# A change to a kernel

A Trainium2 kernel in Tile for eight cores. Each change is traced through the code before it is run; then its result is given, and at the end why.

## The inputs

From the reference program:

~~~python
D_MODEL = 1024
BATCH = 1
SEQ = 512
DEPTH = 1
GRID_W = 64
HEAD_DIM = 64
A_HEADS = D_MODEL // (2 * HEAD_DIM)
A_KV_HEADS = A_HEADS // 4
A_WINDOW = 128
A_BLOCK = 128
B_HEADS = D_MODEL // (2 * HEAD_DIM)
B_KH_MAX = 8
B_KW = 16
D_FF = 4 * D_MODEL
EPS = 1e-6
A_WIDTH = A_HEADS * HEAD_DIM
A_KV_WIDTH = A_KV_HEADS * HEAD_DIM
B_WIDTH = B_HEADS * HEAD_DIM
IN_WIDTH = A_WIDTH + 2 * A_KV_WIDTH + 3 * B_WIDTH + 2 * D_MODEL
DEPTH_2 = 2
N_HEADS = D_MODEL // 128
QK_NOPE_DIM = 64
QK_ROPE_DIM = 32
QK_HEAD_DIM = QK_NOPE_DIM + QK_ROPE_DIM
V_HEAD_DIM = 64
ATTN_WIDTH = N_HEADS * V_HEAD_DIM
Q_LORA_RANK = D_MODEL // 4
KV_LORA_RANK = D_MODEL // 4
ROPE_THETA = 10000.0
Q_BLOCK = 128
FOURIER_WIDTH = D_MODEL // 2
FOURIER_GROUP_DIM = 128
N_FOURIER_GROUPS = FOURIER_WIDTH // FOURIER_GROUP_DIM
N_BRANCHES = 2
NORM_EPS = 1e-6
IN_WIDTH_2 = (Q_LORA_RANK + KV_LORA_RANK + QK_ROPE_DIM + ATTN_WIDTH
            + 2 * FOURIER_WIDTH + N_BRANCHES * D_MODEL)
def setup_float32(seed=0):
    out = dict(first_inputs(seed))
    for name, value in second_inputs(seed + 1).items():
        if name != "x":
            out[name + "_2"] = value
    return out
def setup_float32(seed=0):
    import zlib
    import numpy as np
    out = dict(_drawn_inputs(seed))
    spreads = {}
    factors = {'norm_mix': 8.0,
     'b_gate': 8.0,
     'sink': 8.0,
     'rpb': 6.852,
     'norm_mlp': 3.139,
     'norm_final': 2.822,
     'norm_g_2': 4.31,
     'q_latent_g_2': 8.0,
     'kv_latent_g_2': 8.0,
     'w_uq_2': 3.374,
     'q_head_g_2': 8.0,
     'k_head_g_2': 8.0,
     'b_merge_2': 8.0}
    for name, (base, spread) in spreads.items():
        noise = np.random.default_rng([zlib.crc32(name.encode()), seed]).standard_normal(out[name].shape)
        drawn = base * np.exp(spread * noise) if base else spread * noise
        out[name] = __import__('jax').numpy.asarray(drawn.astype(out[name].dtype))
    for name, factor in factors.items():
        out[name] = (out[name] * factor).astype(out[name].dtype)
    return out
def setup_inputs():
    return {k: jnp.asarray(v).astype(jnp.bfloat16) for k, v in setup_float32(0).items()}
~~~

## The kernel

This version passes the check below. Parts that the changes do not touch are left out, as marked.

~~~python
import contextlib
import numpy as np
import ml_dtypes
import concourse.bass as bass
import concourse.tile as tile
from concourse import mybir
BF = mybir.dt.bfloat16
F32 = mybir.dt.float32
F32R = mybir.dt.float32r
F16 = mybir.dt.float16
ACT = mybir.ActivationFunctionType
AL = mybir.AluOpType
X = mybir.AxisListType.X
AX = ("core_a", "core_b", "hbm")
ALL = [list(range(8))]
EPS = 1e-6
NEG = -1e30
def input_shard_spec():
    return {
        "sink": (None, AX),
        "rpb": (None, AX, None, None),
        "w_up": (None, None, AX),
        "w_down": (None, AX, None),
    }
# ... lines 25 to 84 left out
DBG = None
def kernel(tc, ins, outs):
    nc = tc.nc
    V, S, G, T = nc.vector, nc.scalar, nc.gpsimd, nc.tensor
    D = nc.sync
    pid = nc.sync.partition_id()
    tab = {k: nc.inline_tensor(v, name="tab_" + k) for k, v in _tables().items()}
    ET = mybir.EngineType
    DVE_, ACT_, PE_, POOL_ = ET.DVE, ET.Activation, ET.PE, ET.Pool
    SYNC = mybir.DependencyInfo(mybir.DependencyClass.Sync, mybir.DependencyReason.DATA)
    def dbg(name, ap):
        if DBG is not None and name in DBG:
            d = nc.dram_tensor("dbg_" + name, list(ap.shape), ap.dtype)
            D.dma_start(out=d[:], in_=ap)
    def after(inst, dep):
        tc.add_manual_dep(inst.ins, dep.ins.name, SYNC, reason="load paced behind the exchange")
    recent = []
    def paced(out, in_, gate=None, depth=3):
        i = D.dma_start(out=out, in_=in_)
        if gate is not None:
            after(i, gate)
        if len(recent) >= depth:
            after(i, recent[-depth])
        recent.append(i)
        return i
    es = contextlib.ExitStack()
    with es:
        cp = es.enter_context(tc.sbuf_pool(name="cst", bufs=1))
        wp = es.enter_context(tc.sbuf_pool(name="wts", bufs=1))
        dp = es.enter_context(tc.tile_pool(name="drm", bufs=1, space=bass.MemoryType.DRAM))
        pp = es.enter_context(tc.tile_pool(name="psm", bufs=8, space=bass.MemoryType.PSUM))
        n_ps = [0]
        def PS(shape, dt=F32):
            n_ps[0] += 1
            return pp.tile(shape, dt, name=f"ps{n_ps[0]}", tag="ps")
        mwx = contextlib.ExitStack()
        mw = mwx.enter_context(tc.sbuf_pool(name="mlpw", bufs=1, side="right"))
# ... lines 122 to 124 left out
        lp = l0.enter_context(tc.sbuf_pool(name="l0", bufs=1))
        atp = l0.enter_context(tc.sbuf_pool(name="att0", bufs=1))
        wm = cp.tile([128, 512], BF, name="wm")
        V.memset(wm[:], 0.0)
        def warm(ap, n, cols=512):
            for _ in range(n):
                T.matmul(ap, wm[:, 0:ap.shape[0]], wm[:, 0:cols], start=True, stop=True, skip_group_check=True)
        idb = cp.tile([128, 128], BF, name="idb")
        S.dma_start(out=idb[:], in_=tab["ident"][:, :])
        xt = lp.tile([128, 4, 1024], BF, name="xt", tag="xt")
        for i in range(4):
            D.dma_start(out=xt[:, i, :], in_=ins["x"][0, 128 * i:128 * i + 128, :])
        rowA = cp.tile([8, 128], BF, name="rowA")
        S.dma_start(out=rowA[:], in_=ins["norm_mix"][0].rearrange("(a p) -> a p", p=128))
        rrow = lp.tile([1, 640], BF, name="rrow")
        V.memset(rrow[:], 0.0)
        D.dma_start(out=rrow[0:1, 48:513], in_=ins["rpb"][0].rearrange("h a b -> h (a b)"))
        W = ins["w_in"][0].rearrange("(a p) f -> p a f", p=128)
        wqk = lp.tile([128, 8, 256], BF, name="wqk", tag="Wa")
# ... lines 144 to 146 left out
        rpd = dp.tile([640], BF, name="rpd")
        D.dma_start(out=rpd[:].unsqueeze(0), in_=rrow[:])
        biasA = lp.tile([128, 384], BF, name="biasA")
        D.dma_start(out=biasA[:], in_=tab["biasA"][bass.ds(pid, 1), :, :].rearrange("o p f -> p (o f)"))
        revJ = lp.tile([128, 128], BF, name="revJ")
        D.dma_start(out=revJ[:], in_=tab["revJ"][:, :])
        m8 = lp.tile([128, 2, 64], BF, name="m8")
        D.dma_start(out=m8[:], in_=tab["m8"][:, :, :])
        HHr = lp.tile([128, 14, 64], BF, name="HHr")
# ... lines 156 to 159 left out
        sk = lp.tile([128, 1], BF, name="sk")
        D.dma_start(out=sk[:], in_=ins["sink"][0, 0:1].partition_broadcast(128))
        wv = lp.tile([128, 8, 128], BF, name="wv")
        for dst, off in ((0, (pid // 4) * 64 + 640), (64, pid * 64 + 1792)):
            D.dma_start(out=wv[:, :, dst:dst + 64], in_=W[:, :, bass.ds(off, 64)])
        wg = lp.tile([128, 8, 256], BF, name="wg")
        for dst, off in ((0, pid * 128 + 2304), (128, pid * 128 + 3328)):
            D.dma_start(out=wg[:, :, dst:dst + 128], in_=W[:, :, bass.ds(off, 128)])
        xo = lp.tile([64, 1024], BF, name="xo")
        D.dma_start(out=xo[:], in_=ins["x"][0, bass.ds(pid * 64, 64), :])
        rowB = cp.tile([50, 128], BF, name="rowB")
        G.memset(rowB[:], 0.0)
        D.dma_start(out=rowB[40:42, :], in_=ins["b_gate"][0].rearrange("(b f) -> b f", b=2)[:, bass.ds(pid * 128, 128)])
        perm = lp.tile([128, 3, 128], BF, name="perm")
        D.dma_start(out=perm[:], in_=tab["perm"][:, :, :])
        def small_rows():
            D.dma_start(out=rowB[0:8, :], in_=ins["norm_mlp"][0].rearrange("(a p) -> a p", p=128))
            D.dma_start(out=rowB[8:16, :], in_=ins["norm_final"].rearrange("(a p) -> a p", p=128))
            D.dma_start(out=rowB[16:32, :], in_=ins["norm_g_2"].rearrange("l (a p) -> (l a) p", p=128))
            D.dma_start(out=rowB[32:36, :], in_=ins["q_latent_g_2"].rearrange("l (a p) -> (l a) p", p=128))
            D.dma_start(out=rowB[36:40, :], in_=ins["kv_latent_g_2"].rearrange("l (a p) -> (l a) p", p=128))
            D.dma_start(out=rowB[42:46, :], in_=ins["b_merge_2"].rearrange("l b f -> (l b) f")[:, bass.ds(pid * 128, 128)])
            D.dma_start(out=rowB[46:48, 0:96], in_=ins["q_head_g_2"][:, :])
            D.dma_start(out=rowB[48:50, 0:96], in_=ins["k_head_g_2"][:, :])
        small_rows()
        idf = cp.tile([128, 128], F32, name="idf")
        V.tensor_copy(idf[:], idb[:])
        onef = cp.tile([128, 128], F32, name="onef")
        G.memset(onef[:], 1.0)
        oneb = cp.tile([128, 2], BF, name="oneb")
        G.memset(oneb[:], 1.0)
        oner = cp.tile([128, 2], F32R, name="oner")
        V.tensor_copy(oner[:], onef[:, 0:2])
        mh = cp.tile([128, 8], F32, name="mh")
        G.memset(mh[:], -0.5)
        sel = cp.tile([128, 3, 64], F32, name="sel")
        G.memset(sel[:], 0.0)
        G.memset(sel[:, 1, :], 1.0)
        idh = cp.tile([128, 128], F16, name="idh")
        G.tensor_copy(idh[:], idb[:])
        def rsq(out, in_):
            sh = list(out.shape[1:])
            e = mh[0:out.shape[0], 0:int(np.prod(sh))]
            if len(sh) == 2:
                e = e.rearrange("p (a b) -> p a b", a=sh[0])
            return G.tensor_tensor(out, in_, e, op=AL.pow)
        def rows_to_cols(row, n, name):
            ps = PS([128, n], BF)
            T.transpose(ps[:], row[:], idb[0:n, 0:n])
            t = cp.tile([128, n], F32, name=name)
            V.tensor_copy(t[:], ps[:])
            return t
        xT = lp.tile([128, 8, 512], BF, name="xT")
        st = lp.tile([128, 8], F32, name="st")
        junk = lp.tile([128, 1024], BF, name="junk")
        pw = PS([128, 512])
        warm(pw[:], 5)
        for i in range(4):
            if i == 2:
                gmix = rows_to_cols(rowA, 8, "gmix")
            ps = PS([128, 8, 128], BF)
            for k in range(8):
                T.transpose(ps[:, k, :], xt[:, i, 128 * k:128 * k + 128], idb[:])
            V.tensor_copy(xT[:, :, 128 * i:128 * i + 128], ps[:])
            S.activation(junk[:], xt[:, i, :], ACT.Square, accum_out=st[:, i:i + 1])
        r0 = lp.tile([128, 4], F32, name="r0")
        dg = lp.tile([128, 4, 128], F32, name="dg")
        def fold(w, n, name, off=False, pool_lo=False):
            hi = lp.tile([128, 8, n], BF, name=name + "h", tag={"wg": "Wa"}.get(name, name + "h"))
            lo = lp.tile([128, 8, n], BF, name=name + "l", tag={"wg": "xt"}.get(name, name + "l"))
            def fhi(ks):
                for k in ks:
                    (G if off else V).tensor_scalar(hi[:, k, :], w[:, k, :], gmix[:, k:k + 1], None, op0=AL.mult)
            def flo(ks):
                for k in ks:
                    if pool_lo:
                        if k % 4 == 0:
                            wt = lp.tile([128, 2, n], F32, name="wt", tag="junk")
                        G.tensor_scalar(wt[:, k % 2], w[:, k, :], gmix[:, k:k + 1], None, op0=AL.mult)
                        G.tensor_tensor(lo[:, k, :], wt[:, k % 2], hi[:, k, :], op=AL.subtract)
                        continue
                    V.scalar_tensor_tensor(lo[:, k, :], w[:, k, :], gmix[:, k:k + 1], hi[:, k, :], op0=AL.mult, op1=AL.subtract)
            return (hi, lo), fhi, flo
        mvx = contextlib.ExitStack()
        mvx.enter_context(tc.manual_schedule(engines={DVE_, PE_, ACT_, POOL_}))
        wqkf, fhi, flo = fold(wqk, 256, "wqk")
        wvf, vhi, vlo = fold(wv, 128, "wv", True)
        fhi(range(4))
# ... lines 248 to 251 left out
        flo(range(2, 8))
        V.tensor_tensor(dg[:], idf[:].unsqueeze(1).broadcast_to([128, 4, 128]), r0[:].unsqueeze(2).broadcast_to([128, 4, 128]), op=AL.mult)
        q32 = atp.tile([128, 512], F32, name="q32")
        k32 = atp.tile([128, 512], F32, name="k32")
        qkp = [PS([128, 512]), PS([128, 512])]
        warm(qkp[0][:], 3)
        for kh in range(2):
            for a in range(2):
                for k in range(4 * kh, 4 * kh + 4):
                    T.matmul(qkp[a][:], wqkf[0][:, k, 128 * a:128 * a + 128], xT[:, k, :], start=k == 0, stop=False)
        for a in range(2):
            for k in range(8):
                T.matmul(qkp[a][:], wqkf[1][:, k, 128 * a:128 * a + 128], xT[:, k, :], start=False, stop=k == 7)
            if a == 0:
                ps = PS([128, 512])
                T.matmul(ps[:], onef[:], dg[:].rearrange("p a b -> p (a b)"), start=True, stop=True)
                rB = lp.tile([128, 512], F32, name="rB")
                S.copy(rB[:], ps[:])
        HH = lp.tile([128, 14, 64], BF, name="HH")
        V.tensor_tensor(HH[:], HHr[:], m8[:, 0, :].unsqueeze(1).broadcast_to([128, 14, 64]), op=AL.mult)
        V.tensor_tensor(HH[:], HH[:], m8[:, 1, :].unsqueeze(1).broadcast_to([128, 14, 64]), op=AL.add)
        skf = cp.tile([128, 2], F32, name="skf")
        V.tensor_copy(skf[:, 0:1], sk[:])
        V.tensor_scalar(skf[:, 1:2], sk[:], 8.0, None, op0=AL.mult)
        vhi(range(8))
        vlo(range(4))
        V.tensor_tensor(q32[:], qkp[0][:], rB[:], op=AL.mult)
        vlo(range(4, 6))
        V.tensor_tensor(k32[:], qkp[1][:], rB[:], op=AL.mult)
        vlo(range(6, 8))
        dbg("q32", q32[:])
        wab = {}
        wot = {}
        def load_ab(l, gate=None):
            a = ins["w_proj_a"][0] if l == 0 else ins["w_attn_proj_2"][l - 1]
            b = ins["w_proj_b"][0] if l == 0 else ins["w_fourier_proj_2"][l - 1]
            t = wp.tile([128, 8, 1024], BF, name=f"wab{l}", tag="wab")
            for s_, hf in ((a, 0), (b, 1)):
                r = s_.rearrange("(h d) f -> d h f", d=64)
                for j in range(2):
                    paced(t[64 * hf:64 * hf + 64, 4 * j:4 * j + 4, :], r[:, 4 * j:4 * j + 4, :], gate)
            wab[l] = t
        def load_out(l, gate=None):
            a = ins["w_out"][0] if l == 0 else ins["w_out_2"][l - 1]
            t = wp.tile([128, 8, 1024], BF, name=f"wout{l}", tag="wout")
            r = a.rearrange("(k p) f -> p k f", p=128)
            for j in range(4):
                paced(t[:, 2 * j:2 * j + 2, :], r[:, 2 * j:2 * j + 2, :], gate)
            wot[l] = t
        load_ab(0)
        wups = mw.tile([128, 8, 512], BF, name="wups")
        r_ = ins["w_up"][0].rearrange("(k p) f -> p k f", p=128)
        for j in range(2):
            paced(wups[:, 4 * j:4 * j + 4, :], r_[:, 4 * j:4 * j + 4, :])
        load_out(0)
        wdns = mw.tile([128, 4, 1024], BF, name="wdns")
# ... lines 308 to 310 left out
        wup = mw.tile([128, 8, 512], F32R, name="wup")
        wdn = mw.tile([128, 4, 1024], F32R, name="wdn")
        PA = atp.tile([128, 4, 384], F32, name="PA")
        PB = atp.tile([128, 4, 512], F32, name="PB")
        mx = atp.tile([128, 8], F32, name="mx")
        nb = atp.tile([128, 8], F32, name="nb")
        sm = atp.tile([128, 8], F32, name="sm")
        esk = atp.tile([128, 4], F32, name="esk")
        rc = atp.tile([128, 8], F32, name="rc")
        vr = atp.tile([128, 4, 2, 192], F32R, name="vr")
        G.tensor_copy(vr[:, :, :, 64:128], sel[:, 0, :].unsqueeze(1).unsqueeze(1).broadcast_to([128, 4, 2, 64]))
        kbs = [list(range(max(0, i - 1), min(4, i + 2))) for i in range(4)]
        def scores(i):
            n = 128 * len(kbs[i])
            k0 = 128 * kbs[i][0]
            off = k0 - 128 * (i - 1)
            pa = PS([128, 512])
            pb = PS([128, 512])
            qs = slice(128 * i, 128 * i + 128)
            T.matmul(pa[:, 0:n], q32[0:64, qs], k32[0:64, k0:k0 + n], start=True, stop=True)
            T.matmul(pb[:], q32[64:128, qs], k32[64:128, :], start=True, stop=False)
            T.matmul(pb[:], revJ[:], HH[:, 6 - 2 * i:14 - 2 * i, :], start=False, stop=True)
            V.tensor_tensor_reduce(out=PA[:, i, 0:n], in0=pa[:, 0:n], in1=biasA[:, off:off + n], scale=1.0, scalar=skf[:, 1:2],
                                   op0=AL.add, op1=AL.max, accum_out=mx[:, i:i + 1])
            V.tensor_scalar(nb[:, i:i + 1], mx[:, i:i + 1], -0.125, None, op0=AL.mult)
            V.reduce_max(mx[:, 4 + i:5 + i], pb[:], axis=X)
            V.tensor_scalar(nb[:, 4 + i:5 + i], mx[:, 4 + i:5 + i], -0.125, None, op0=AL.mult)
            S.activation(PA[:, i, 0:n], PA[:, i, 0:n], ACT.Exp, bias=nb[:, i:i + 1], scale=0.125, accum_out=sm[:, i:i + 1])
            S.activation(PB[:, i, :], pb[:], ACT.Exp, bias=nb[:, 4 + i:5 + i], scale=0.125, accum_out=sm[:, 4 + i:5 + i])
        vps = PS([128, 4, 128])
        def values(p, tiles):
            for i in tiles:
                for k in range(8):
                    T.matmul(vps[:, i, :], xT[:, k, 128 * i:128 * i + 128], wvf[p][:, k, :], start=p == 0 and i == 0 and k == 0,
                             stop=p == 1 and i == 3 and k == 7, skip_group_check=True)
        def values_out():
            for i in range(4):
                o = vr[:, i, 0, :].rearrange("p (a b) -> p a b", a=3)[:, 0:3:2, :]
                o2 = vr[:, i, 1, :].rearrange("p (a b) -> p a b", a=3)[:, 0:3:2, :]
                pv = vps[:, i, :].rearrange("p (a b) -> p a b", a=2)
                S.activation(o, pv, ACT.Copy, scale=r0[:, i:i + 1])
                V.scalar_tensor_tensor(o2, pv, r0[:, i:i + 1], o.bitcast(F32), op0=AL.mult, op1=AL.subtract)
        rsb = atp.tile([128, 2, 256], F32, name="rsb")
        y32 = atp.tile([128, 8, 64], F32, name="y32")
        ysd = l0t.tile([128, 8, 128], BF, name="ysd0")
        yrc = l0t.tile([128, 8, 128], BF, name="yrc0")
        kAs = [sorted(set(kbs[2 * p]) | set(kbs[2 * p + 1])) for p in range(2)]
        PTs, dgs = {}, {}
        def pair_t(p):
            i0, i1 = 2 * p, 2 * p + 1
            S.activation(esk[:, i0:i0 + 2], nb[:, i0:i0 + 2], ACT.Exp, bias=skf[:, 0:1])
            V.tensor_tensor(sm[:, i0:i0 + 2], sm[:, i0:i0 + 2], esk[:, i0:i0 + 2], op=AL.add)
            smv = sm[:].rearrange("p (a b) -> p a b", a=2)[:, :, i0:i0 + 2]
            rcv = rc[:].rearrange("p (a b) -> p a b", a=2)[:, :, i0:i0 + 2]
            V.reciprocal(rcv, smv)
            kA = kAs[p]
            dg2 = dgs[p] = atp.tile([128, 4, 128], F32, name="dg2", bufs=2)
            G.tensor_copy(rcp[:, p].rearrange("p (a b) -> p a b", a=2), rcv)
            G.tensor_tensor(dg2[:], idf[:].unsqueeze(1).broadcast_to([128, 4, 128]), rcp[:, p].unsqueeze(2).broadcast_to([128, 4, 128]), op=AL.mult)
            PT = PTs[p] = atp.tile([128, 7, 256], F32R, name="PT", bufs=2)
            for t0, kl, P_, isA in ((0, kA[:2], PA, True), (2, kA[2:], PA, True), (3, [0, 1], PB, False), (5, [2, 3], PB, False)):
                ps = PS([128, 2, 256])
                spans = []
                for n, kb in enumerate(kl):
                    for m, i in enumerate((i0, i1)):
                        if isA and kb not in kbs[i]:
                            continue
                        j = kbs[i].index(kb) if isA else kb
                        T.transpose(ps[:, n, 128 * m:128 * m + 128], P_[:, i, 128 * j:128 * j + 128], idf[:])
                        a = 256 * n + 128 * m
                        if spans and spans[-1][1] == a:
                            spans[-1][1] = a + 128
                        else:
                            spans.append([a, a + 128])
                for a, b in spans:
                    (V.tensor_copy if isA else S.copy)(PT[:, t0:t0 + len(kl)].rearrange("p a b -> p (a b)")[:, a:b],
                                                       ps[:].rearrange("p a b -> p (a b)")[:, a:b])
        def pair_v(p):
            i0, i1 = 2 * p, 2 * p + 1
            kA, PT, dg2 = kAs[p], PTs[p], dgs[p]
            yp_ = PS([128, 256])
            f = True
            for hl in range(2):
                full = [kb for kb in kA if kb in kbs[i0] and kb in kbs[i1]]
                part = [kb for kb in kA if kb not in full]
                for kb in full:
                    T.matmul(yp_[:], vr[:, kb, hl, 0:128], PT[:, kA.index(kb), :], start=f, stop=False, skip_group_check=True)
                    f = False
                for kb in part:
                    m = 0 if kb in kbs[i0] else 1
                    T.matmul(yp_[:, 128 * m:128 * m + 128], vr[:, kb, hl, 0:128], PT[:, kA.index(kb), 128 * m:128 * m + 128], start=False, stop=False, skip_group_check=True)
                for kb in range(4):
                    T.matmul(yp_[:], vr[:, kb, hl, 64:192], PT[:, 3 + kb, :], start=False, stop=hl == 1 and kb == 3, skip_group_check=True)
            ps = PS([128, 256])
            for a in range(2):
                T.matmul(ps[:], sel[:, 1 - a:3 - a, :].rearrange("p a b -> p (a b)"), dg2[:, 2 * a:2 * a + 2].rearrange("p a b -> p (a b)"), start=a == 0, stop=a == 1)
            S.copy(rsb[:, p], ps[:])
            ys = slice(4 * p, 4 * p + 4)
            V.tensor_tensor(y32[:, ys].rearrange("p a b -> p (a b)"), yp_[:], rsb[:, p], op=AL.mult)
            S.copy(ysd[:, ys, 0:64], y32[:, ys])
            V.tensor_tensor(ysd[:, ys, 64:128], y32[:, ys], ysd[:, ys, 0:64], op=AL.subtract)
        rcp = atp.tile([128, 2, 4], F32, name="rcp")
        wgf, ghi, glo = fold(wg, 256, "wg", True, True)
        ghi(range(8))
        values(0, (0, 1))
        scores(0)
        values(0, (2,))
        scores(1)
        values(0, (3,))
        glo(range(4))
        scores(2)
        values(1, (0, 1))
        scores(3)
        values(1, (2, 3))
# ... lines 425 to 427 left out
        glo(range(4, 8))
        for k in range(8):
            G.tensor_copy(wup[:, k, :], wups[:, k, :])
        vec = rows_to_cols(rowB, 50, "vec")
        hb = cp.tile([128, 6], F32, name="hb")
        V.tensor_scalar(hb[:], vec[:, 40:46], 0.5, None, op0=AL.mult)
        tsd = atp.tile([128, 2, 8, 64], F32, name="tsd")
        trc = l0t.tile([128, 2, 8, 64], F32, name="trc0")
        def gate0_mm(ps, g, p):
            for k in range(8):
                T.matmul(ps[:], wgf[p][:, k, 128 * g:128 * g + 128], xT[:, k, :], start=p == 0 and k == 0, stop=p == 1 and k == 7)
        def gate0(ps, g):
            gt = atp.tile([128, 512], F32, name="gt")
            V.tensor_tensor(gt[:], ps[:], rB[:], op=AL.mult)
            S.activation(tsd[:, g].rearrange("p a b -> p (a b)"), gt[:], ACT.Tanh, scale=0.5, bias=hb[:, g:g + 1])
        A2A = dict(rearrange="R p S f -> S p R f")
        AG = dict(repeat="R p f -> S p R f")
        pg = PS([128, 512])
        gate0_mm(pg, 0, 0)
        pair_v(0)
        pair_v(1)
        gate0_mm(pg, 0, 1)
        dbg("y32", y32[:])
        with tc.collective(replica_groups=ALL, shared_outs=[yrc[:], trc[:]], sems=3) as cc:
            inc = cc.remote_dma_broadcast_einops(yrc[:], ysd[:], remote_sem=cc.sems[0], **A2A)
            gate0(pg, 0)
            pg = PS([128, 512])
            vecb = cp.tile([128, 4], BF, name="vecb")
            V.tensor_copy(vecb[:], vec[:, 46:50])
            gq = cp.tile([128, 3, 2], F32, name="gq")
            ps = PS([128, 3, 2])
            for a in range(3):
                c = 0 if a == 0 else 2
                T.matmul(ps[:, a, :], perm[:, a, :], vecb[:, c:c + 2], start=True, stop=True)
            V.tensor_copy(gq[:], ps[:])
            xoT = l0t.tile([128, 8, 64], F32, name="xoT")
# ... lines 464 to 467 left out
            gate0_mm(pg, 1, 0)
            gate0_mm(pg, 1, 1)
            inc1 = cc.remote_dma_broadcast_einops(trc[:, 0], tsd[:, 0], remote_sem=cc.sems[1], **A2A)
            gate0(pg, 1)
            inc2 = cc.remote_dma_broadcast_einops(trc[:, 1], tsd[:, 1], remote_sem=cc.sems[2], **A2A)
            cc.wait_inc(cc.sems[0], inc, acquire=[yrc[:]])
            cc.wait_inc(cc.sems[1], inc1, acquire=[trc[:, 0]])
            cc.wait_inc(cc.sems[2], inc2, acquire=[trc[:, 1]])
        for k in range(4):
            for j in range(2):
                G.tensor_copy(wdn[:, k, 512 * j:512 * j + 512], wdns[:, k, 512 * j:512 * j + 512])
        mvx.close()
        l0.close()
        tp = es.enter_context(tc.sbuf_pool(name="tmp", bufs=1))
        def vb(c, n):
            return vec[:, c:c + n].unsqueeze(2).broadcast_to([128, n, 64])
        def proj(l, yr, npass, tga, tgb, w=0):
            md = []
            merged = None
            for hf in range(2):
                ya = PS([128, 4, 64])
                yb = PS([128, 4, 64])
                if hf == 0 and w:
                    warm(ya[:].rearrange("p a b -> p (a b)"), w, 256)
                    warm(yb[:].rearrange("p a b -> p (a b)"), w, 256)
# ... lines 493 to 502 left out
                ma = tp.tile([128, 4, 64], F32, name="ma", bufs=2)
                mb = tp.tile([128, 4, 64], F32, name="mb", bufs=2)
                mt = tp.tile([128, npass, 4, 64], BF if npass == 2 else F16, name=f"md{npass}", bufs=2)
# ... lines 506 to 508 left out
                if npass == 2:
                    V.tensor_tensor(ma[:], ma[:], mb[:], op=AL.add)
                    S.copy(mt[:, 0], ma[:])
                    V.tensor_tensor(mt[:, 1], ma[:], mt[:, 0], op=AL.subtract)
                else:
                    V.tensor_tensor(mt[:, 0], ma[:], mb[:], op=AL.add)
                md.append(mt)
            return md, merged
        def wout(l, md, npass):
# ... lines 518 to 520 left out
            for kh, mos in ((0, (0, 1)), (1, (0,)), (1, (1,))):
                for k in range(4):
                    for p in range(npass):
                        for mo in mos:
                            for mm in range(4):
                                m = 4 * mo + mm
                                T.matmul(po[mo][:, mm, :], wot[l][:, 4 * kh + k, 128 * m:128 * m + 128], md[kh][:, p, k, :],
                                         start=kh == 0 and k == 0 and p == 0 and mm == 0, stop=kh == 1 and k == 3 and p == npass - 1 and mm == 3,
                                         skip_group_check=True)
            return po
        W2 = {}
        def w2_early(l, wq, gate, prep=True):
            w = ins["w_in_2"][l].rearrange("(a p) f -> p a f", p=128)
            lat = wq.tile([128, 8, 544], BF, name=f"wlat{l}")
            for j in range(2):
                paced(lat[:, 4 * j:4 * j + 4, :], w[:, 4 * j:4 * j + 4, 0:544], gate)
            pe = wq.tile([128, 8, 128], BF, name=f"wpe{l}")
            uqs = wq.tile([128, 2, 8, 96], BF, name=f"uqs{l}")
            paced(uqs[:], ins["w_uq_2"][l].rearrange("(k p) (h f) -> p k h f", p=128, f=96), gate)
            uq = wq.tile([128, 2, 8, 128], BF, name=f"uq{l}")
            ukv = None
            if prep:
                ukv = wq.tile([128, 2, 1024], BF, name=f"ukv{l}")
# ... lines 544 to 549 left out
        def w2_prep(l, r):
            lat, pe, uq, ukv, uqs = r
            for d, s_ in ((0, 512), (16, 528), (32, 512), (48, 528), (64, 528), (80, 512), (96, 528), (112, 512)):
                G.tensor_copy(pe[:, :, d:d + 16], lat[:, :, s_:s_ + 16])
            for k in range(2):
                G.tensor_copy(uq[:, k, :, 0:96], uqs[:, k])
                G.tensor_copy(uq[:, k, :, 96:112], uqs[:, k, :, 80:96])
                G.tensor_copy(uq[:, k, :, 112:128], uqs[:, k, :, 64:80])
        def w2_col(l, wq, gate):
            w = ins["w_in_2"][l].rearrange("(a p) f -> p a f", p=128)
            col = wq.tile([128, 8, 512], BF, name=f"wcol{l}")
            for dst, off, n in ((128, (pid // 2) * 128 + 1056, 128), (0, pid * 64 + 544, 64), (64, pid * 64 + 1568, 64),
                                (256, pid * 128 + 2080, 128), (384, pid * 128 + 3104, 128)):
                paced(col[:, :, dst:dst + n], w[:, :, bass.ds(off, n)], gate)
            return (col,)
        cpl = es.enter_context(tc.sbuf_pool(name="c2", bufs=1))
        gfg = cpl.tile([128, 8], F32, name="gfg")
        V.tensor_tensor(gfg[:], vec[:, 8:16], vec[:, 16:24], op=AL.mult)
        def rope_load(l, pool, gate):
            t = pool.tile([128, 3, 512], F32, name=f"rope{l}")
            paced(t[:], tab["rope"][:, :, :], gate)
            return t
        md, merged0 = proj(0, yrc, 2, trc[:, 0], trc[:, 1])
        po = wout(0, md, 2)
        x1 = cp.tile([128, 8, 64], F32, name="x1")
        x2 = cp.tile([128, 8, 64], F32, name="x2")
        mlx = contextlib.ExitStack()
        mp = mlx.enter_context(tc.sbuf_pool(name="mlp", bufs=1))
        xs = mp.tile([128, 8, 64], F32R, name="xs")
        sq = mp.tile([128, 8, 64], BF, name="sq")
# ... lines 580 to 586 left out
        def tokbc(r, n, w=0):
            d = tp.tile([64, n, 64], F32, name=f"tokd{n}", bufs=2)
            V.tensor_tensor(d[:], idf[0:64, 0:64].unsqueeze(1).broadcast_to([64, n, 64]), r.unsqueeze(2).broadcast_to([64, n, 64]), op=AL.mult)
            ps = PS([128, n, 64])
            warm(ps[:].rearrange("p a b -> p (a b)"), w, 64 * n)
            T.matmul(ps[:], onef[0:64, :], d[:], start=True, stop=True)
            return ps
        xps = [(0, 1), (1, 2), (2, 4), (4, 6), (6, 8)]
        xe = [mp.tile([128, 8, b - a, 64], F32R, name=f"xe{j}", tag=f"xe{j}") for j, (a, b) in enumerate(xps)]
# ... lines 596 to 602 left out
        vv = tp.tile([64, 2], F32, name="vv")
        def token_var():
            ps = PS([64, 1])
            for k in range(8):
                T.matmul(ps[:], sq[:, k, :], oneb[:, 0:1], start=k == 0, stop=k == 7)
            V.tensor_scalar(vv[:, 0:1], ps[:], 1.0 / 1024, EPS, op0=AL.mult, op1=AL.add)
            V.tensor_scalar(vv[:, 1:2], vv[:, 0:1], vv[:, 0:1], EPS, op0=AL.mult, op1=AL.mult)
        def token_var2():
            vps = tokbc(vv[:, 0:1], 1)
            vB = mp.tile([128, 64], F32, name="vB")
            S.copy(vB[:], vps[:, 0, :])
            for j, (a, b) in enumerate(pieces):
                V.tensor_tensor(rvs[j][:, 8].rearrange("p (a b) -> p a b", b=64), x1[:, a:b], vB[:].unsqueeze(1).broadcast_to([128, b - a, 64]), op=AL.mult)
        rvs = [mp.tile([128, 9, 64 * (b - a)], F32, name=f"rv{a}") for j, (a, b) in enumerate(pieces)]
# ... lines 617 to 626 left out
        u = mp.tile([128, 4, 512], F32R, name="u")
        for m in range(4):
            ur = mp.tile([128, 512], F32, name="ur", bufs=2)
# ... lines 630 to 638 left out
        def layer_begin(l, first):
            s = L()
            s.l, s.first, s.np = l, first, 2 if l == 0 else 1
            s.n = 0
            s.sq = tp.tile([128, 2, 8, 64], BF, name="lsq0")
            s.ht = tp.tile([128, 8, 64], F32, name="lht")
            s.g = gfg if first else vec[:, 16 + 8 * l:24 + 8 * l]
            s.hs = tp.tile([128, s.np, 8, 64], BF if s.np == 2 else F16, name=f"lhs{s.np}")
            return s
        def feed_hi(s, x, a, b, fast=False):
# ... lines 649 to 659 left out
            E_ = V if fast else G
# ... lines 661 to 687 left out
        def down_mm(ms):
            for m in ms:
                pd[m] = PS([128, 512])
            for k in range(4):
                for m in ms:
                    i_ = T.matmul(pd[m][:], wdn[:, k, 128 * m:128 * m + 128], u[:, k, :], start=k == 0, stop=k == 3)
            return i_
        with tc.collective(replica_groups=ALL, shared_outs=[t[:, 0:8] for t in rvs], sems=5) as cc:
            incs = []
            sds = [mp.tile([128, 8, b - a, 64], F32, name=f"sd{j}", tag=f"xe{(j + 2) % 5}") for j, (a, b) in enumerate(pieces)]
            def stage(m, E_):
                j = [j for j, (a, b) in enumerate(pieces) if a <= m < b][0]
                a, b = pieces[j]
                E_(sds[j][:, :, m - a, :], pd[m][:].rearrange("p (a b) -> p a b", a=8))
                if m == b - 1:
                    incs.append(cc.remote_dma_broadcast_einops(rvs[j][:, 0:8], sds[j][:].rearrange("p a b c -> p a (b c)"), remote_sem=cc.sems[j], **A2A))
# ... lines 704 to 721 left out
            dft = w2p.tile([128, 2, 4, 512], F16, name="dft")
            cd = w2p.tile([128, 128], F16, name="cd")
            onr = w2p.tile([128, 128], F32R, name="onr")
# ... lines 725 to 728 left out
            uk1 = w2p.tile([128, 2, 1024], BF, name="ukv1")
            def reduce(j):
                a, b = pieces[j]
                if j == 3:
                    r = rvs[j]
                    for h in (4, 2, 1):
                        G.tensor_tensor(r[:, 0:h], r[:, 0:h], r[:, h:2 * h], op=AL.add)
                    return G.tensor_tensor(x2[:, a], r[:, 0], r[:, 8], op=AL.add)
                return V.tensor_reduce(out=x2[:, a:b].rearrange("p a b -> p (a b)"), in_=rvs[j][:].rearrange("p r f -> p f r"), op=AL.add, axis=X)
# ... lines 738 to 749 left out
        def layer(s, xin, on_k, mid, late):
            mls = contextlib.ExitStack()
            mls.enter_context(tc.manual_schedule(engines={DVE_, PE_, ACT_, POOL_}))
            r = layer_(s, xin, on_k, mid, late, mls)
            return r
        def layer_(s, xin, on_k, mid, late, mls):
            l, first, npass = s.l, s.first, s.np
            lat, pe, uq, ukv, col = W2[l]
            h16 = yp.tile([128, 8, 64], F16, name="h16", tag="h16")
            he = [yp.tile([128, 8, 256], F16, name=f"he{a}", tag=f"he{a}") for a in range(2)]
            kps = yp.tile([128, 64], F32, name="kps")
            kpr = yp.tile([128, 2, 8, 64], F32, name="kpr")
            qd = yp.tile([128, 8, 64], F32, name="qd", tag="E")
            qr = yp.tile([128, 8, 64], F32, name="qr")
            kd = yp.tile([128, 8, 64], F32, name="kd", tag="C")
            kr = yp.tile([128, 8, 64], F32, name="kr")
            xn = xin
            with tc.collective(replica_groups=ALL, shared_outs=[he[0][:], he[1][:], kpr[64:128], qr[:], kr[:]], sems=5) as cc:
                def heads(c):
                    ps = PS([128, 8, 64])
                    for p in range(npass):
                        for k in range(2):
                            for h in range(8):
                                wt = uq[:, k, h, :] if c == 0 else ukv[:, k, 128 * h:128 * h + 128]
                                T.matmul(ps[:, h, :], wt, ls[:, p, c + k, :], start=p == 0 and k == 0 and h == 0,
                                         stop=p == npass - 1 and k == 1 and h == 7, skip_group_check=True)
                    return ps
                lsq = yp.tile([128, 4, 64], F32R, name="lsq", tag="lsq")
                S.activation(lsq[:], s.pl[:, 0:4], ACT.Square)
                t = yp.tile([64, 2], F32, name="t")
                rt = yp.tile([64, 2], F32, name="rt")
                if first:
                    V.tensor_scalar(t[:, 1:2], s.st[:, 0:1], 1.0 / 1024, vv[:, 1:2], op0=AL.mult, op1=AL.add)
                    te = yp.tile([64, 1], F32, name="te")
# ... lines 784 to 788 left out
                le = yp.tile([64, 1], F32, name="le")
                V.tensor_scalar(le[:], t[:, 0:1], EPS, None, op0=AL.mult)
                lg = yp.tile([128, 4, 64], F32, name="lg", tag="lg")
                V.tensor_tensor(lg[:].rearrange("p (a b) c -> p a b c", a=2), s.pl[:, 0:4].rearrange("p (a b) c -> p a b c", a=2),
                                vec[:, 32:40].rearrange("p (a b) -> p a b", a=2)[:, :, 2 * l:2 * l + 2].unsqueeze(3).broadcast_to([128, 2, 2, 64]), op=AL.mult)
                ls = yp.tile([128, npass, 4, 64], BF if npass == 2 else F16, name=f"ls{npass}")
# ... lines 795 to 801 left out
                lt = yp.tile([64, 2], F32, name="lt")
                V.tensor_scalar(lt[:], ps[:, :, 0], 1.0 / 256, le[:], op0=AL.mult, op1=AL.add)
                lr = yp.tile([64, 2], F32, name="lr")
# ... lines 805 to 813 left out
                rkp = yp.tile([128, 64], F32, name="rkp")
                S.copy(rkp[:], rps[:, 0, :])
                lrb = yp.tile([128, 2, 64], F32, name="lrb")
# ... lines 817 to 844 left out
            cols = ((pu, 128), (pz, 0), (pg0, 256), (pg1, 384))
            def cmk(c, ks):
                pc, off = cols[c]
                for k in ks:
                    T.matmul(pc[:], col[:, k, off:off + 128], he[k // 4][:, :, 64 * (k % 4):64 * (k % 4) + 64], start=k == 0, stop=k == 7)
            def cmm(c, a):
                cmk(c, range(4 * a, 4 * a + 4))
            fl = lambda t: t.rearrange("p a b -> p (a b)")
            ks = yp.tile([128, 512], F32R, name="ks", tag="lsq")
            kc = yp.tile([128, 512], F32, name="kc", tag="A")
            k1 = yp.tile([128, 512], F32, name="k1", tag="B")
            qs = yp.tile([128, 512], F32R, name="qs", tag="lg")
            hr = yp.tile([128, 2, 4], F32, name="hr8")
            ht8 = yp.tile([128, 2, 4], F32, name="ht8")
            qt = F32 if l == 0 else F16
            kp = kc if l == 0 else yp.tile([128, 512], F16, name="kp16")
            qp = yp.tile([128, 512], qt, name=f"qp{l}")
# ... lines 862 to 875 left out
            v16 = yp.tile([128, 512], F16, name="v16")
# ... lines 877 to 880 left out
            u16 = yp.tile([128, 512], F16, name="u16")
# ... lines 882 to 887 left out
            dk = yp.tile([128, 4, 128], bt, name=f"dk{l}", tag="dk")
# ... lines 889 to 892 left out
            rkB = yp.tile([128, 512], F32, name="rkB", tag="lsq")
            S.copy(rkB[:], pkr[:])
            vt = yp.tile([128, 4, 64], F16, name="vt")
# ... lines 896 to 898 left out
            def score(i):
                ps = PS([128, 512])
                T.matmul(ps[:], qp[:, 128 * i:128 * i + 128], kp[:], start=True, stop=True)
                pss.append(ps)
            score(0)
            score(1)
            if first:
                rx = tokbc(rt[:, 1:2], 1)
                rxs = yp.tile([128, 64], F32, name="rxs")
                S.copy(rxs[:], rx[:, 0, :])
            if first:
                xn = cp.tile([128, 8, 64], F32, name="x3")
# ... lines 911 to 918 left out
            tz = yp.tile([128, 512], F32, name="tz", tag="A" if l else "C")
            sc = 96.0 ** -0.5
            rq = yp.tile([128, 2, 4], F32, name="rq")
            V.tensor_scalar(rq[:, 1], hr[:, 0], -sc, None, op0=AL.mult)
            V.tensor_scalar(rq[:, 0], hr[:, 0], sc, None, op0=AL.mult)
            P = yp.tile([128, 4, 512], F16, name="P", tag="P")
            mx = yp.tile([128, 4], F32, name="mx2")
            nb = yp.tile([128, 4], F32, name="nb2")
            sm = yp.tile([128, 4], F32, name="sm2")
            rc = yp.tile([128, 4], F32, name="rc2")
            ys = yp.tile([128, 8, 64], F16, name="ys")
            gsd = yp.tile([128, 2, 8, 64], F16, name="gsd", tag="gsd")
            def gate(g, pg):
                S.activation(gsd[:, g], pg[:], ACT.Tanh, scale=0.5, bias=hb[:, 2 + 2 * l + g:3 + 2 * l + g])
            def softmax(i):
                sn = yp.tile([128, 512], F32, name="sn", bufs=2)
                V.tensor_tensor_reduce(out=sn[:], in0=pss[i][:], in1=rkB[:], scale=1.0, scalar=-3.0e38, op0=AL.mult, op1=AL.max,
                                       accum_out=mx[:, i:i + 1])
                V.tensor_tensor(nb[:, i:i + 1], mx[:, i:i + 1], rq[:, 1, i:i + 1], op=AL.mult)
                S.activation(P[:, i, :], sn[:], ACT.Exp, bias=nb[:, i:i + 1], scale=rq[:, 0, i:i + 1], accum_out=sm[:, i:i + 1])
            def norm(i):
                V.reciprocal(rc[:, i:i + 1], sm[:, i:i + 1])
                V.tensor_scalar(P[:, i, :], P[:, i, :], rc[:, i:i + 1], None, op0=AL.mult)
            PT = yp.tile([128, 4, 512], F16, name="PT")
            def transp(i):
                pt = PS([128, 4, 128], F16)
                for kb in range(4):
                    T.transpose(pt[:, kb, :], P[:, i, 128 * kb:128 * kb + 128], idh[:])
                return lambda: V.tensor_copy(PT[:, :, 128 * i:128 * i + 128], pt[:])
            ab = yp.tile([128, 4, 128], F16, name="ab")
# ... lines 949 to 964 left out
            zz = yp.tile([128, 512], F32, name="zz", tag="B")
# ... lines 966 to 983 left out
            def pvmm(i):
                for kb in range(4):
                    T.matmul(of[0:64, 128 * i:128 * i + 128], vt[:, kb, :], PT[:, kb, 128 * i:128 * i + 128], start=kb == 0, stop=kb == 3, skip_group_check=True)
# ... lines 987 to 999 left out
            yr = yp.tile([128, 8, 64], F16, name="yr")
            trc = yp.tile([128, 2, 8, 64], F16, name="trc2")
            with tc.collective(replica_groups=ALL, shared_outs=[yr[:], trc[:]], sems=2) as cc:
# ... lines 1003 to 1008 left out
                cc.wait_inc(cc.sems[1], i_y, acquire=[yr[:]])
                cc.wait_inc(cc.sems[0], i_g, acquire=[trc[:]])
            if not first:
                mid()
# ... lines 1013 to 1016 left out
        def l1_loads(g):
            load_ab(1, g)
            load_out(1, g)
            paced(uk1[:], ins["w_ukv_2"][1].rearrange("(k p) f -> p k f", p=128), g)
        def l1_late(g):
            W2[1] = w2l["e"][:3] + (uk1,) + w2_col(1, w2p, g)
        def l1_mid():
            w2_prep(1, w2l["e"])
# ... lines 1025 to 1028 left out
        x4 = cp.tile([128, 8, 64], F32, name="x4")
# ... lines 1030 to 1036 left out
        def l2_loads(g):
            load_ab(2, g)
            load_out(2, g)
        def l2_mid():
            w2l["x4h"] = x4h = yp.tile([128, 8, 64], F16, name="x4h", tag="h16")
            G.tensor_scalar(x4h[:], x4[:], 2.0, None, op0=AL.mult)
        _, md = layer(lay1, x4, l2_loads, l2_mid, nop)
        x4h = w2l["x4h"]
        ob = yp.tile([64, 4, 256], BF, name="ob", tag="gsd")
        og = [yp.tile([64, 8, 256], BF, name=f"og{j}", tag=("A", "B", "C", "E")[j]) for j in range(4)]
# ... lines 1047 to 1066 left out
~~~

## The check

Each version is built for the chip and then run in the instruction-level simulator with its race detector on. The run must end, and the outputs must be finite and agree with the reference within bounds. A version can fail by a data race, a semaphore race, a deadlock, NaN or inf, wrong values, a read of memory that it has not written, or a refusal by the build. The simulator fills memory that was never written with NaN and refuses most reads of bytes that still belong to an earlier tile. Tile gives a tile its slot at its first write; tiles of one tag take their slots in the order in which the code first writes them, while other ready work may be reordered; a deadlock over slots is found when the kernel is built.

## Change 1, to the kernel above

~~~diff
--- before.py
+++ after.py
@@ -224,26 +224,20 @@
             S.activation(junk[:], xt[:, i, :], ACT.Square, accum_out=st[:, i:i + 1])
         r0 = lp.tile([128, 4], F32, name="r0")
         dg = lp.tile([128, 4, 128], F32, name="dg")
-        def fold(w, n, name, off=False, pool_lo=False):
-            hi = lp.tile([128, 8, n], BF, name=name + "h", tag={"wg": "Wa"}.get(name, name + "h"))
-            lo = lp.tile([128, 8, n], BF, name=name + "l", tag={"wg": "xt"}.get(name, name + "l"))
+        def fold(w, n, name):
+            hi = lp.tile([128, 8, n], BF, name=name + "h")
+            lo = lp.tile([128, 8, n], BF, name=name + "l")
             def fhi(ks):
                 for k in ks:
-                    (G if off else V).tensor_scalar(hi[:, k, :], w[:, k, :], gmix[:, k:k + 1], None, op0=AL.mult)
+                    V.tensor_scalar(hi[:, k, :], w[:, k, :], gmix[:, k:k + 1], None, op0=AL.mult)
             def flo(ks):
                 for k in ks:
-                    if pool_lo:
-                        if k % 4 == 0:
-                            wt = lp.tile([128, 2, n], F32, name="wt", tag="junk")
-                        G.tensor_scalar(wt[:, k % 2], w[:, k, :], gmix[:, k:k + 1], None, op0=AL.mult)
-                        G.tensor_tensor(lo[:, k, :], wt[:, k % 2], hi[:, k, :], op=AL.subtract)
-                        continue
                     V.scalar_tensor_tensor(lo[:, k, :], w[:, k, :], gmix[:, k:k + 1], hi[:, k, :], op0=AL.mult, op1=AL.subtract)
             return (hi, lo), fhi, flo
         mvx = contextlib.ExitStack()
         mvx.enter_context(tc.manual_schedule(engines={DVE_, PE_, ACT_, POOL_}))
         wqkf, fhi, flo = fold(wqk, 256, "wqk")
-        wvf, vhi, vlo = fold(wv, 128, "wv", True)
+        wvf, vhi, vlo = fold(wv, 128, "wv")
         fhi(range(4))
         flo(range(2))
         V.tensor_scalar(st[:, 4:8], st[:, 0:4], 1.0 / 1024, EPS, op0=AL.mult, op1=AL.add)
@@ -274,11 +268,10 @@
         V.tensor_copy(skf[:, 0:1], sk[:])
         V.tensor_scalar(skf[:, 1:2], sk[:], 8.0, None, op0=AL.mult)
         vhi(range(8))
+        V.tensor_tensor(q32[:], qkp[0][:], rB[:], op=AL.mult)
         vlo(range(4))
-        V.tensor_tensor(q32[:], qkp[0][:], rB[:], op=AL.mult)
-        vlo(range(4, 6))
         V.tensor_tensor(k32[:], qkp[1][:], rB[:], op=AL.mult)
-        vlo(range(6, 8))
+        vlo(range(4, 8))
         dbg("q32", q32[:])
         wab = {}
         wot = {}
@@ -298,6 +291,9 @@
             for j in range(4):
                 paced(t[:, 2 * j:2 * j + 2, :], r[:, 2 * j:2 * j + 2, :], gate)
             wot[l] = t
+        xTr = mw.tile([128, 8, 512], F32R, name="xTr", tag="wdn")
+        for k in range(8):
+            G.tensor_copy(xTr[:, k, :], xT[:, k, :])
         load_ab(0)
         wups = mw.tile([128, 8, 512], BF, name="wups")
         r_ = ins["w_up"][0].rearrange("(k p) f -> p k f", p=128)
@@ -309,7 +305,8 @@
         for j in range(2):
             paced(wdns[:, 2 * j:2 * j + 2, :], r_[:, 2 * j:2 * j + 2, :])
         wup = mw.tile([128, 8, 512], F32R, name="wup")
-        wdn = mw.tile([128, 4, 1024], F32R, name="wdn")
+        for k in range(8):
+            G.tensor_copy(wup[:, k, :], wups[:, k, :])
         PA = atp.tile([128, 4, 384], F32, name="PA")
         PB = atp.tile([128, 4, 512], F32, name="PB")
         mx = atp.tile([128, 8], F32, name="mx")
@@ -365,8 +362,8 @@
             V.reciprocal(rcv, smv)
             kA = kAs[p]
             dg2 = dgs[p] = atp.tile([128, 4, 128], F32, name="dg2", bufs=2)
-            G.tensor_copy(rcp[:, p].rearrange("p (a b) -> p a b", a=2), rcv)
-            G.tensor_tensor(dg2[:], idf[:].unsqueeze(1).broadcast_to([128, 4, 128]), rcp[:, p].unsqueeze(2).broadcast_to([128, 4, 128]), op=AL.mult)
+            V.tensor_copy(rcp[:, p].rearrange("p (a b) -> p a b", a=2), rcv)
+            V.tensor_tensor(dg2[:], idf[:].unsqueeze(1).broadcast_to([128, 4, 128]), rcp[:, p].unsqueeze(2).broadcast_to([128, 4, 128]), op=AL.mult)
             PT = PTs[p] = atp.tile([128, 7, 256], F32R, name="PT", bufs=2)
             for t0, kl, P_, isA in ((0, kA[:2], PA, True), (2, kA[2:], PA, True), (3, [0, 1], PB, False), (5, [2, 3], PB, False)):
                 ps = PS([128, 2, 256])
@@ -410,32 +407,25 @@
             S.copy(ysd[:, ys, 0:64], y32[:, ys])
             V.tensor_tensor(ysd[:, ys, 64:128], y32[:, ys], ysd[:, ys, 0:64], op=AL.subtract)
         rcp = atp.tile([128, 2, 4], F32, name="rcp")
-        wgf, ghi, glo = fold(wg, 256, "wg", True, True)
-        ghi(range(8))
+        wgr = lp.tile([128, 8, 256], F32R, name="wgr", tag="xt")
+        for k in range(8):
+            S.activation(wgr[:, k, :], wg[:, k, :], ACT.Copy, scale=gmix[:, k:k + 1])
         values(0, (0, 1))
-        scores(0)
-        values(0, (2,))
-        scores(1)
-        values(0, (3,))
-        glo(range(4))
-        scores(2)
-        values(1, (0, 1))
-        scores(3)
-        values(1, (2, 3))
+        for i in range(4):
+            scores(i)
+        values(0, (2, 3))
+        values(1, range(4))
         pair_t(0)
         values_out()
         pair_t(1)
-        glo(range(4, 8))
-        for k in range(8):
-            G.tensor_copy(wup[:, k, :], wups[:, k, :])
         vec = rows_to_cols(rowB, 50, "vec")
         hb = cp.tile([128, 6], F32, name="hb")
         V.tensor_scalar(hb[:], vec[:, 40:46], 0.5, None, op0=AL.mult)
         tsd = atp.tile([128, 2, 8, 64], F32, name="tsd")
         trc = l0t.tile([128, 2, 8, 64], F32, name="trc0")
-        def gate0_mm(ps, g, p):
-            for k in range(8):
-                T.matmul(ps[:], wgf[p][:, k, 128 * g:128 * g + 128], xT[:, k, :], start=p == 0 and k == 0, stop=p == 1 and k == 7)
+        def gate0_mm(ps, g, ks):
+            for k in ks:
+                T.matmul(ps[:], wgr[:, k, 128 * g:128 * g + 128], xTr[:, k, :], start=k == 0, stop=k == 7)
         def gate0(ps, g):
             gt = atp.tile([128, 512], F32, name="gt")
             V.tensor_tensor(gt[:], ps[:], rB[:], op=AL.mult)
@@ -443,15 +433,17 @@
         A2A = dict(rearrange="R p S f -> S p R f")
         AG = dict(repeat="R p f -> S p R f")
         pg = PS([128, 512])
-        gate0_mm(pg, 0, 0)
+        gate0_mm(pg, 0, range(8))
         pair_v(0)
+        gate0(pg, 0)
         pair_v(1)
-        gate0_mm(pg, 0, 1)
         dbg("y32", y32[:])
         with tc.collective(replica_groups=ALL, shared_outs=[yrc[:], trc[:]], sems=3) as cc:
             inc = cc.remote_dma_broadcast_einops(yrc[:], ysd[:], remote_sem=cc.sems[0], **A2A)
-            gate0(pg, 0)
             pg = PS([128, 512])
+            gate0_mm(pg, 1, range(8))
+            inc1 = cc.remote_dma_broadcast_einops(trc[:, 0], tsd[:, 0], remote_sem=cc.sems[1], **A2A)
+            gate0(pg, 1)
             vecb = cp.tile([128, 4], BF, name="vecb")
             V.tensor_copy(vecb[:], vec[:, 46:50])
             gq = cp.tile([128, 3, 2], F32, name="gq")
@@ -465,14 +457,11 @@
             for k in range(8):
                 T.transpose(ps[:, k, :], xo[:, 128 * k:128 * k + 128], idb[0:64, 0:64])
             V.tensor_copy(xoT[:], ps[:])
-            gate0_mm(pg, 1, 0)
-            gate0_mm(pg, 1, 1)
-            inc1 = cc.remote_dma_broadcast_einops(trc[:, 0], tsd[:, 0], remote_sem=cc.sems[1], **A2A)
-            gate0(pg, 1)
             inc2 = cc.remote_dma_broadcast_einops(trc[:, 1], tsd[:, 1], remote_sem=cc.sems[2], **A2A)
             cc.wait_inc(cc.sems[0], inc, acquire=[yrc[:]])
             cc.wait_inc(cc.sems[1], inc1, acquire=[trc[:, 0]])
             cc.wait_inc(cc.sems[2], inc2, acquire=[trc[:, 1]])
+        wdn = mw.tile([128, 4, 1024], F32R, name="wdn", tag="wdn")
         for k in range(4):
             for j in range(2):
                 G.tensor_copy(wdn[:, k, 512 * j:512 * j + 512], wdns[:, k, 512 * j:512 * j + 512])
~~~

### Trace

1. Hunks in order.
   - `fold` loses `off`, `pool_lo` and its explicit tags. The `wt` tile on tag "junk" goes, and `wv`'s hi half moves from Pool to Vector.
   - The `q32` multiply moves before `vlo(range(4))`, and the last four `vlo` trips merge.
   - New `xTr` [128,8,512] F32R in `mw`, tag "wdn", is filled by eight Pool copies.
   - The `wup` copies move earlier on Pool, and the `wdn` tile call moves away.
   - `rcp` and `dg2` move from Pool to Vector.
   - `wgf` (hi and lo) becomes `wgr` [128,8,256] F32R, tag "xt", written by ScalarE. The `values` and `scores` order changes.
   - `gate0_mm` becomes one F32R pass over eight k.
   - `gate0(pg, 0)` moves between the `pair_v` calls. The second gate and `inc1` move up inside the collective.
   - `wdn` is created after the collective, tag "wdn".

2. Do the untagged `hi` and `lo` of the two folds now share one slot? They carry `name=name + "h"` and `name=name + "l"`. `rvs` is a list built with only `name=f"rv{a}"`, and its members must all live at once as shared outputs of one collective, so a tile's name serves as its tag. The slots are "wqkh", "wqkl", "wvh" and "wvl", the strings that the old `.get` defaults returned. Four separate slots remain.

3. Sizes of the tag reuse, in bytes per partition. `xTr` is 8·512·4 = 16384, and `wdn` is 4·1024·4 = 16384. `wgr` is 8·256·4 = 8192, and `xt` is 4·1024·2 = 8192. "Wa" keeps `wqk` at 8·256·2 = 4096. "junk" keeps 2048. No slot grows.

4. Who writes `xTr` before its first read? `G.tensor_copy(xTr[:, k, :], xT[:, k, :])` runs for k = 0 to 7, with 512 columns each. At k=0 it reads `xT[:, 0, :]`, which four Vector copies filled, 128 columns per i. At k=7 it reads the last row of the same four copies. `gate0_mm` reads `xTr[:, k, :]` for the same k and 512 columns. All bytes are written under that name, and both tiles are tracked. Pool reads SBUF only, and writes F32R as the `wup` copies do. Covered.

5. Can `xTr` and `wdn` overwrite each other or deadlock over the slot? The first write of `xTr` precedes the first write of `wdn` on Pool. `wdn` needs the release of `xTr`, whose last readers are the matmuls of `gate0_mm(pg, 1, range(8))`. Those wait for `wgr`, `xTr` and a PSUM slot, none of which needs a `wdn` copy. The `wdn` copies come after the collective's waits, and the waits depend on those gates and on no later Pool work. There is no cycle. `down_mm` takes `wdn` from the later binding, made before its first call.

6. `wgr` in the slot of `xt`: the accessors of `xt` are the x loads, 32 transposes and four `Square` activations, all earlier in program order. ScalarE's eight `Copy` activations therefore wait only on finished or earlier PE work, and on the `wg` load and `gmix`. Each takes `gmix[:, k:k + 1]` as a [128,1] scale, which the Trainium skill's ScalarE page allows as a per-partition pointer. k=0, 3 and 7 fill 256 columns each. Both gates read `128 * g` to `128 * g + 128`, so 0–127 and 128–255. The bytes match.

7. Do the values agree? Formerly hi + lo in bf16 represented w·gmix, in two passes over bf16 x. Now one F32R product w·gmix multiplies F32R copies of bf16 x, and `start=k == 0, stop=k == 7` closes one group of eight. The factor `rB` and the tanh are unchanged. Question: is one F32R rounding too coarse? `values_out` keeps a second half for `vr`, which suggests that F32R drops bits. The MLP, however, runs one F32R pass with `u` and `wdn`. The Trainium skill does not give F32R's mantissa. The rounding sits on gate logits that pass through tanh. It remains a modest risk, with nothing printed that shows a failure.

8. Vector reorder: `vhi(range(8))`, `q32`, `vlo(0..3)`, `k32`, `vlo(4..7)`. `q32` needs `qkp[0]` and `rB`, from PE and a ScalarE copy issued earlier. All `vlo` writes precede `values(1, range(4))` in program order, and dependencies cover the reads. Vector reads `wv` and `gmix` in SBUF, which is legal.

9. `vps` accumulation: the order is p=0 with i=0,1, then four scores, then p=0 with i=2,3, then p=1 with i=0..3. `start` is true only at p=0, i=0, k=0, which per the Trainium skill's PSUM page clears the bits of the whole bank. Tiles i=1,2,3 at k=0 then find clear bits in their own columns and overwrite. p=1 adds. `stop` falls at p=1, i=3, k=7, the last one. The scores use other banks, since each PS tile is padded to one. The sums hold.

10. PSUM slots, eight in all: `vps`, then pa/pb pairs. At `scores(3)`, `vps`, pa0, pb0, pa1, pb1, pa2, pb2 and pa3 are eight, so pb3 waits for a release. pa0 is freed by `tensor_tensor_reduce`, and pb0 by `reduce_max` and an `Exp`. Vector and ScalarE reach those without needing pb3 or `values(0, (2, 3))`. ScalarE's `wgr` work sits in front but needs no PSUM. Progress continues.

11. Pool order is now `xTr`, `wup`, `vr` middle. `wup` waits for the `wups` load. That load follows `load_ab(0)` in `paced` with depth 3 and no gate, and waits only on earlier loads, so it needs no later Pool work. `pair_v` waits on `vr` through its dependency. The wait for `wups` delays but does not block.

12. `rcp` and `dg2` on Vector: `rcv` comes from `V.reciprocal`, and tracked dependencies order the chain. `rcp` is allocated before `pair_t(0)` is called. The inputs are in SBUF. Legal.

13. Gates and sends: `gate0(pg, 0)` runs after `pair_v(0)`. ScalarE's order is the `rsb` copy, the `ysd` copy, then tanh; Vector's is `y32`, the subtraction, then `gt`. Each waits on something earlier. `hb` is set before. `inc1` reads `tsd[:, 0]`, written before the collective. `gate0(pg, 1)` writes `tsd[:, 1]` in disjoint bytes, and `inc2` follows it. `gt` has one slot, so its second write waits for the first tanh. Semaphores 0, 1 and 2 each keep one increment and one wait, with `acquire` on matching halves. `tsd` is not a shared output, so the earlier write touches no remote buffer.

14. Partly left out: the lines after `flo(range(2))`, which set `r0`. The names `ghi`, `glo` and `wgf` have no printed use left. The riskiest new access is `wdn` in the slot of `xTr`, closed by the tracked release after the gate matmuls. The F32R rounding of the gate weights is the only open doubt. The forecast is a pass.

Verdict before the run: it passes the check (chance of passing: 84 in 100).

### Result

The version passed the check.

## Why change 1 passed

A near version read memory that it had not written, or went out of bounds:

~~~text
concourse.bass_interp.WorkerFailure: Worker process crashed during simulation: 1 (exit code 1), 2 (exit code 1), 3 (exit code 1), 4 (exit code 1), 5 (exit code 1), 6 (exit code 1), 7 (exit code 1), 8 (exit code 1)
Worker 1 raised RuntimeError: Attempt to read data for sbuf tensor wvl_255 (id: 38) accessed memory that's uninitialized
(The other workers' errors are in this exception's `raised`, and on stderr.)
~~~

From that version to this one:

~~~diff
--- before.py
+++ after.py
@@ -272,4 +272,5 @@
         vlo(range(4))
         V.tensor_tensor(k32[:], qkp[1][:], rB[:], op=AL.mult)
+        vlo(range(4, 8))
         dbg("q32", q32[:])
         wab = {}
~~~

The easiest break was the regrouping of `vlo`. `values(1, range(4))` runs `for k in range(8)` with `wvf[p][:, k, :]` at p=1, so it reads all eight slices of `wvl`. Slices 0 to 3 come from `vlo(range(4))`. Slices 4 to 7 come only from `vlo(range(4, 8))`, which replaces the old pair `vlo(range(4, 6))` and `vlo(range(6, 8))`. Each trip writes `lo[:, k, :]`, 128 columns, and all eight precede the matmuls in the code, so the tracked dependency orders them.

The near version lacks exactly that line. Half of `wvl` then has no writer, and its run stops with "sbuf tensor wvl_255 ... accessed memory that's uninitialized". The message names the tensor but no instruction. The likely reader is the `values(1, range(4))` matmul at k=4, the first to touch an unwritten slice. The deciding rule is that a plain matmul's read of unwritten bytes is refused, and the message shows it.

The other risks close as well. `wdn` in the slot of `xTr` is first written after the gate matmuls in the code, and `wgr` overwrites `xt` only after its transposes and squares. The pass shows the F32R gate stays within bounds on these inputs.

On a chip. No chip run of this version is shown, and a pass in the simulator leaves that open.

The trace in hindsight. Step 8 decided it, giving `vlo(0..3)` and `vlo(4..7)` before `values(1, range(4))`, all eight slices.

Step 13 is false where it says semaphores "each keep one increment and one wait": each push adds 2 from each of 8 senders, 16 in all (32 for a Shared destination), and `wait_inc` declares that count and by default executes nothing.

Step 5 is false in "the waits depend on those gates": by default those waits execute nothing. The `wdn` copies wait on the slot's release and on `wdns`; no cycle still holds.

Step 7 guessed that F32R drops bits from `values_out`. The pass settles that doubt for the simulator only. Step 14 rested on left-out lines for `r0`.

To carry over. When calls that fill a tile slice by slice are regrouped, list the union of written indices and compare it with the reader's full loop, here k from 0 to 7.
